# A change to a kernel

A Trainium2 kernel in Tile for eight cores. Each change is traced through the code before it is run; then its result is given, and at the end why.

## The inputs

From the reference program:

~~~python
D_MODEL = 2048
BATCH = 1
SEQ = 256
DEPTH = 2
ROPE_THETA = 10000.0
LN_EPS = 1e-5
RET_HEADS = 4
RET_HEAD_DIM = 256
RET_WIDTH = RET_HEADS * RET_HEAD_DIM
RET_CHUNK = 128
CONV_CHANNELS = D_MODEL - RET_WIDTH
CONV_TAPS = 31
EVEN_IN = 4 * RET_WIDTH + 2 * CONV_CHANNELS
DSA_HEADS = 16
DSA_HEAD_DIM = D_MODEL // DSA_HEADS
DSA_KV_HEADS = 4
IDX_HEADS = 16
IDX_DIM = 64
TOPK_MAX = 256
QUERY_BLOCK = 128
ODD_IN = DSA_HEADS * DSA_HEAD_DIM + 2 * DSA_KV_HEADS * DSA_HEAD_DIM + IDX_HEADS * IDX_DIM + IDX_DIM + IDX_HEADS
N_EXPERTS = 16
N_GROUPS = 4
EXPERTS_PER_GROUP = N_EXPERTS // N_GROUPS
TOP_K = 2
EXPERT_FF = 512
N_EVEN = (DEPTH + 1) // 2
N_ODD = DEPTH // 2
DEEPNORM_ALPHA = (2 * DEPTH) ** 0.25
DEEPNORM_BETA = (8 * DEPTH) ** -0.25
kernel_name = 'hybrid_retention_conformer_dsa_moe'
f32 = jnp.float32
_drawn_inputs = setup_float32
def setup_float32(seed: int = 0) -> dict:
    key = jax.random.key(0)
    ks = jax.random.split(key, 18)
    def nrm(k, shape, scale):
        return jax.random.normal(k, shape, f32) * scale
    return {
        'x': nrm(ks[0], (BATCH, SEQ, D_MODEL), 1.0),
        'even_w_in': nrm(ks[1], (N_EVEN, D_MODEL, EVEN_IN), D_MODEL ** -0.5),
        'even_ret_gn_g': 1.0 + nrm(ks[2], (N_EVEN, RET_WIDTH), 0.02),
        'even_conv_w': nrm(ks[3], (N_EVEN, CONV_TAPS, CONV_CHANNELS), CONV_TAPS ** -0.5),
        'even_conv_b': nrm(ks[4], (N_EVEN, CONV_CHANNELS), 0.02),
        'even_conv_ln_g': 1.0 + nrm(ks[5], (N_EVEN, CONV_CHANNELS), 0.02),
        'even_conv_ln_b': nrm(ks[6], (N_EVEN, CONV_CHANNELS), 0.02),
        'even_w_out': nrm(ks[7], (N_EVEN, D_MODEL, D_MODEL), D_MODEL ** -0.5 * DEEPNORM_BETA),
        'odd_w_in': nrm(ks[8], (N_ODD, D_MODEL, ODD_IN), D_MODEL ** -0.5),
        'odd_w_out': nrm(ks[9], (N_ODD, DSA_HEADS * DSA_HEAD_DIM, D_MODEL), (DSA_HEADS * DSA_HEAD_DIM) ** -0.5 * DEEPNORM_BETA),
        'mix_ln_g': 1.0 + nrm(ks[10], (DEPTH, D_MODEL), 0.02),
        'mix_ln_b': nrm(ks[11], (DEPTH, D_MODEL), 0.02),
        'moe_w_gu': nrm(ks[12], (DEPTH, N_EXPERTS, D_MODEL, 2 * EXPERT_FF), D_MODEL ** -0.5),
        'moe_w_down': nrm(ks[13], (DEPTH, N_EXPERTS, EXPERT_FF, D_MODEL), EXPERT_FF ** -0.5 * DEEPNORM_BETA),
        'ffn_ln_g': 1.0 + nrm(ks[14], (DEPTH, D_MODEL), 0.02),
        'ffn_ln_b': nrm(ks[15], (DEPTH, D_MODEL), 0.02),
        'router_w': nrm(ks[16], (D_MODEL, N_EXPERTS), D_MODEL ** -0.5),
        'router_b': nrm(ks[17], (N_EXPERTS,), 0.01),
    }
def setup_float32(seed=0):
    import zlib
    import numpy as np
    out = dict(_drawn_inputs(seed))
    spreads = {}
    factors = {'even_ret_gn_g': 4.18,
     'even_conv_ln_b': 2.804,
     'even_conv_b': 3.498,
     'even_conv_ln_g': 3.01}
    for name, (base, spread) in spreads.items():
        noise = np.random.default_rng([zlib.crc32(name.encode()), seed]).standard_normal(out[name].shape)
        drawn = base * np.exp(spread * noise) if base else spread * noise
        out[name] = __import__('jax').numpy.asarray(drawn.astype(out[name].dtype))
    for name, factor in factors.items():
        out[name] = (out[name] * factor).astype(out[name].dtype)
    return out
def setup_inputs():
    return {k: jnp.asarray(v).astype(jnp.bfloat16) for k, v in setup_float32(0).items()}
~~~

## The kernel

This version passes the check below.

~~~python
import numpy as np
import ml_dtypes
import concourse.bass as bass
from concourse import mybir
BF = mybir.dt.bfloat16
F32 = mybir.dt.float32
F16 = mybir.dt.float16
ALU = mybir.AluOpType
ACT = mybir.ActivationFunctionType
AX = mybir.AxisListType
ALPHA = 4.0 ** 0.25
EPS = 1e-5
GROUPS = [list(range(8))]
NEG = -1e30
def input_shard_spec():
    return {
        "moe_w_gu": (None, ("core_a", "core_b", "hbm"), None, None),
        "moe_w_down": (None, ("core_a", "core_b", "hbm"), None, None),
        "odd_w_out": (None, ("core_a", "core_b", "hbm"), None),
    }
def _tables():
    t = {}
    f32 = np.float32
    bf = ml_dtypes.bfloat16
    sel = np.zeros((128, 2, 32), f32)
    for R in range(8):
        for p in range(16):
            for b in range(2):
                sel[R * 16 + p, b, b * 16 + p] = 1.0
    i = np.arange(128)
    def rot(n):
        m = np.zeros((n, n), f32)
        for d in range(n // 2):
            m[d + n // 2, d] = -1.0
            m[d, d + n // 2] = 1.0
        return m
    z64 = np.zeros((64, 64), f32)
    rot64 = np.block([[rot(64), z64], [z64, rot(64)]])
    dup = np.concatenate([np.eye(64, dtype=f32)] * 2, 1)
    rotdup = np.concatenate([rot(64)] * 2, 1)
    pad = np.zeros((64, 128), f32)
    selj = np.zeros((128, 128), f32)
    for j in range(4):
        selj[j] = (i // 16) % 4 == j
    t["id"] = np.eye(128).astype(bf)
    t["tb"] = np.concatenate([np.triu(np.ones((128, 128)), 1), sel.reshape(128, 64), rot64,
                              np.concatenate([dup, pad]), np.concatenate([rotdup, pad]), rot(128), selj], 1).astype(bf)
    pos = np.arange(256).astype(f32)
    def cs(half):
        inv = (10000.0 ** (-np.arange(half, dtype=np.float64) / half)).astype(f32)
        ang = pos[:, None] * inv[None, :]
        return np.cos(ang.astype(np.float64)).T.astype(f32), np.sin(ang.astype(np.float64)).T.astype(f32)
    t["rope"] = np.concatenate(cs(128), 1).astype(f32)
    t["rope64"] = np.concatenate([np.tile(m, (2, 1)) for m in cs(64)], 1).astype(f32)
    t["rope32"] = np.concatenate([np.tile(m, (4, 1)) for m in cs(32)], 1).astype(f32)
    blk = ((i[:, None] % 16 == i[None, :] % 16) & (i[:, None] // 64 == i[None, :] // 64)) / 2048.0
    t["tf"] = np.concatenate([blk, np.tile(np.arange(64)[None] - 1000.0, (128, 1))], 1).astype(f32)
    dec = np.zeros((8, 128, 2, 256), f32)
    q = np.arange(256)
    for r in range(8):
        lg = np.log(1.0 - 2.0 ** (-5.0 - (r // 2)))
        for kt in range(2):
            k = kt * 128 + np.arange(128)
            d = q[None, :] - k[:, None]
            dec[r, :, kt, :] = np.where(d >= 0, np.exp(np.maximum(d, 0) * lg), 0.0)
    own = np.zeros((8, 128, 64), f32)
    selh = np.zeros((8, 128, 2), f32)
    cm = np.zeros((8, 32, 256), f32)
    for r in range(8):
        for p in range(16):
            for b in range(2):
                own[r, 16 * r + p, b * 32 + b * 16 + p] = 1.0
        for hh in range(2):
            selh[r, 64 + 2 * r + hh, hh] = 1.0
        for a in range(2):
            for p in range(16):
                T = a * 128 + r * 16 + p
                cm[r, a * 16 + p] = np.where(np.arange(256) <= T, 0.0, NEG)
    t["dec"] = np.concatenate([dec.reshape(8, 128, 512)[:, :, np.r_[0:256, 384:512]], selh], 2).astype(f32)
    t["own"] = own.astype(bf)
    t["cmask"] = cm
    return t
def kernel(tc, ins, outs):
    from contextlib import ExitStack
    with ExitStack() as es:
        es.enter_context(tc.manual_schedule())
        _body(tc, ins, outs, es)
def _body(tc, ins, outs, es):
    from contextlib import ExitStack
    nc = tc.nc
    x = ins["x"][0]
    out = outs[0]
    T = {k: nc.inline_tensor(v, name="tb_" + k) for k, v in _tables().items()}
    cp = es.enter_context(tc.sbuf_pool(name="const", bufs=1))
    wp = es.enter_context(tc.sbuf_pool(name="wts", bufs=13))
    ap_ = es.enter_context(tc.sbuf_pool(name="acts", bufs=1))
    sp = es.enter_context(tc.sbuf_pool(name="small", bufs=2))
    pp = es.enter_context(tc.psum_pool(name="ps", bufs=8))
    p0_open = ExitStack()
    p0 = p0_open.enter_context(tc.sbuf_pool(name="phase0", bufs=1))
    V, S, G, PE = nc.vector, nc.scalar, nc.gpsimd, nc.tensor
    def psum(shape, dt=F32):
        return pp.tile(shape, dt, name="ps", tag="ps")
    flip = [0]
    def evac(o, i):
        flip[0] ^= 1
        if flip[0]:
            V.tensor_copy(o, i)
        else:
            S.copy(o, i)
    def warm(n, rhs):
        ps = psum([128, 512])
        for i in range(n):
            PE.matmul(ps[:], lhsT=ident, rhs=rhs, start=True, stop=True)
    ld = nc.sync.dma_start
    gld = nc.gpsimd.dma_start
    xt = ap_.tile([128, 2, 2048], BF, name="xt", tag="htok")
    for i in range(2):
        for a in range(2):
            ld(out=xt[:, a, i * 1024:(i + 1) * 1024], in_=x[a * 128:(a + 1) * 128, i * 1024:(i + 1) * 1024])
    ident_t = cp.tile([128, 128], BF, name="ident")
    ld(out=ident_t[:], in_=T["id"][:])
    ident = ident_t[:]
    pid = nc.sync.partition_id()
    head = pid // 2
    pidv = nc.vector.partition_id()
    pidg = nc.gpsimd.partition_id()
    def rowb(nm, src, n=128):
        t = p0.tile([128, n], BF, name="rb_" + nm)
        gld(out=t[:], in_=src.broadcast_to([128, n]))
        return t
    cw = p0.tile([31, 128], BF, name="cw")
    gld(out=cw[:], in_=ins["even_conv_w"][0][:, bass.ds(pidg * 128, 128)])
    cb = p0.tile([1, 128], BF, name="cb")
    gld(out=cb[:], in_=ins["even_conv_b"][:, bass.ds(pidg * 128, 128)])
    cl_g = rowb("clg", ins["even_conv_ln_g"][:, bass.ds(pidg * 128, 128)])
    cl_b = rowb("clb", ins["even_conv_ln_b"][:, bass.ds(pidg * 128, 128)])
    gn_g = rowb("gng", ins["even_ret_gn_g"][:, bass.ds(pidg * 128, 128)])
    own = p0.tile([128, 64], BF, name="own")
    gld(out=own[:], in_=T["own"][:].rearrange("r p q -> p r q")[:, bass.ds(pidg, 1)].rearrange("p o q -> p (o q)"))
    stream = []
    def wld(out, in_):
        stream.append((out, in_))
    def pump(n=10 ** 6):
        for o_, i_ in stream[:n]:
            ld(out=o_, in_=i_)
        del stream[:n]
    def hold(ap):
        t = sp.tile([1, 4], ap.dtype, name="hold")
        ld(out=t[:], in_=ap)
    def wseg(src, offs, n, kk=0):
        t = wp.tile([128, 16, 256], BF, name="ring", tag="ring")
        kk = 512 // n
        for c, off in enumerate(offs):
            sl = slice(off, off + n) if isinstance(off, int) else bass.ds(off, n)
            for i in range(0, 16, kk):
                wld(out=t[:, i:i + kk, c * n:(c + 1) * n], in_=src[:, i:i + kk, sl])
        return t
    def wrows(srcs):
        t = wp.tile([128, 2, 2048], BF, name="ring", tag="ring")
        for i, sr in enumerate(srcs):
            for c in range(4):
                wld(out=t[:, i, c * 512:(c + 1) * 512], in_=sr[:, c * 512:(c + 1) * 512])
        return t
    ew = ins["even_w_in"][0].rearrange("(k p) c -> p k c", p=128)
    w_gab = wseg(ew, [pid * 128 + 4096, pid * 128 + 5120], 128)
    w_q = wseg(ew, [head * 256], 256)
    pump()
    rope0 = p0.tile([128, 512], F32, name="rope0")
    ld(out=rope0[:], in_=T["rope"][:])
    rcos, rsin = rope0[:, 0:256], rope0[:, 256:512]
    pump()
    tb = cp.tile([128, 832], BF, name="tb")
    ld(out=tb[:], in_=T["tb"][:])
    tri = tb[:, 0:128]
    sel = tb[:, 128:192].rearrange("p (b m) -> p b m", b=2)
    rot64, dup, rotdup, rot128, selj = (tb[:, o:o + 128] for o in (192, 320, 448, 576, 704))
    w_k = wseg(ew, [head * 256 + 1024], 256)
    pump()
    dec = p0.tile([128, 386], F32, name="dec")
    ld(out=dec[:], in_=T["dec"][:].rearrange("r p q -> p r q")[:, bass.ds(pid, 1)].rearrange("p o q -> p (o q)"))
    selh = cp.tile([128, 2], F32, name="selh")
    w_v = wseg(ew, [head * 256 + 2048], 256)
    w_g = wseg(ew, [pid * 128 + 3072], 128)
    wo = ins["even_w_out"][0]
    w_o0 = wrows([wo[bass.ds(pid * 128 + 1024, 128), :], wo[bass.ds(pid * 128, 128), :]])
    pump()
    tf = cp.tile([128, 192], F32, name="tf")
    ld(out=tf[:], in_=T["tf"][:])
    blk, iota = tf[:, 0:128], tf[:, 128:192]
    rw = cp.tile([128, 16, 16], BF, name="rw")
    ld(out=rw[:], in_=ins["router_w"].rearrange("(c p) e -> p c e", p=128))
    rb = cp.tile([32, 16], BF, name="rb")
    ld(out=rb[:], in_=ins["router_b"][:].unsqueeze(0).broadcast_to([32, 16]))
    def moe_weights(l):
        W = [[{}, []] for e in range(2)]
        for e in range(2):
            gu = ins["moe_w_gu"][l, e].rearrange("(k p) c -> p k c", p=128)
            for c in (0, 2, 1, 3):
                W[e][0][c] = wseg(gu, [c * 256], 256)
        for c in range(2):
            for e in range(2):
                dn = ins["moe_w_down"][l, e].rearrange("(k p) c -> p k c", p=128)
                W[e][1].append(wrows([dn[:, c * 2 + i, :] for i in range(2)]))
        return W
    W0 = moe_weights(0)
    PUMP = [46, 12, 60, 12]
    pump(PUMP.pop(0))
    ones = cp.tile([128, 128], BF, name="ones")
    G.memset(ones[:], 1.0)
    mhalf = cp.tile([128, 2], F32, name="mhalf")
    G.memset(mhalf[:], -0.5)
    u = ap_.tile([128, 286], F16, name="u")
    G.memset(u[:, 0:30], 0.0)
    ident16 = cp.tile([128, 128], F16, name="ident16")
    V.tensor_copy(ident16[:], ident)
    identf = cp.tile([128, 128], F32, name="identf")
    V.tensor_copy(identf[:], ident)
    alphaI = cp.tile([128, 128], F32, name="alphaI")
    V.tensor_scalar(alphaI[:], ident, ALPHA, None, ALU.mult)
    def rstd_of(var_ap, n, eps):
        P = var_ap.shape[0]
        r = sp.tile([128, 2], F32, name="rsr")
        src = var_ap
        if eps is not None:
            v = sp.tile([128, 2], F32, name="rsv")
            V.tensor_scalar(v[:P, :n], var_ap, eps, None, ALU.add)
            src = v[:P, :n]
        G.tensor_tensor(r[:P, :n], src, mhalf[:P, :n], ALU.pow)
        return r
    def silu2(o, h_ap, shape, other=None):
        n = int(np.prod(shape[1:]))
        t = sp.tile([128, 512], F32, name="sg", tag="s2")
        tv = t[:shape[0], :n]
        S.activation(tv, h_ap, ACT.Tanh, scale=0.5)
        if other is None:
            V.scalar_tensor_tensor(o, tv, 1.0, h_ap, ALU.add, ALU.mult)
        else:
            V.scalar_tensor_tensor(tv, tv, 1.0, h_ap, ALU.add, ALU.mult)
            V.scalar_tensor_tensor(o, tv, 0.5, other, ALU.mult, ALU.mult)
    xT = ap_.tile([128, 16, 256], BF, name="xT", tag="xT")
    for g4 in range(4):
        ps = psum([128, 4, 256], BF)
        for c in range(4):
            for a in range(2):
                PE.transpose(ps[:, c, a * 128:(a + 1) * 128], xt[:, a, (g4 * 4 + c) * 128:(g4 * 4 + c + 1) * 128], ident)
        evac(xT[:, g4 * 4:(g4 + 1) * 4, :], ps[:])
    cwf_ps = psum([128, 31], BF)
    PE.transpose(cwf_ps[:], cw[:], ident_t[:31, :31])
    cwT = p0.tile([128, 31], F32, name="cwT")
    V.tensor_copy(cwT[:], cwf_ps[:])
    diag = ap_.tile([128, 32, 128], BF, name="diag", tag="parth")
    for t in range(31):
        if t % 3:
            V.tensor_scalar(diag[:, t, :], ident, cwT[:, t:t + 1], None, ALU.mult)
        else:
            S.activation(diag[:, t, :], ident, ACT.Copy, scale=cwT[:, t:t + 1])
    def projT(w, c0):
        ps = psum([128, 256])
        for k in range(16):
            PE.matmul(ps[:], lhsT=w[:, k, c0:c0 + 128], rhs=xT[:, k, :], start=k == 0, stop=k == 15)
        return ps
    ps_gb = projT(w_gab, 128)
    ps_ga = projT(w_gab, 0)
    sg = sp.tile([128, 512], F32, name="sg", tag="s2")
    S.activation(sg[:, :256], ps_gb[:], ACT.Tanh, scale=0.5)
    V.tensor_scalar(sg[:, :256], sg[:, :256], 0.5, 0.5, ALU.mult, ALU.add)
    V.tensor_tensor(u[:, 30:286], sg[:, :256], ps_ga[:], ALU.mult)
    q1 = projT(w_q, 0)
    ps_cv = psum([128, 2, 128])
    cstat = p0.tile([128, 2, 6], F32, name="cstat")
    cy = p0.tile([128, 2, 128], F32, name="cy")
    for a in range(2):
        for t in range(31):
            PE.matmul(ps_cv[:, a, :], lhsT=u[:, a * 128 + t:a * 128 + t + 128], rhs=diag[:, t, :], start=t == 0, stop=False)
        PE.matmul(ps_cv[:, a, :], lhsT=ones[0:1, :], rhs=cb[:], start=False, stop=True)
    for a in range(2):
        V.bn_stats(cstat[:, a, :], ps_cv[:, a, :])
    S.copy(cy[:], ps_cv[:])
    cst_r = p0.tile([128, 8, 12], F32, name="cstr")
    with tc.collective(replica_groups=GROUPS, shared_outs=[cst_r[:]], sems=1) as cc:
        (s0,) = cc.sems
        inc = cc.remote_dma_broadcast_einops(cst_r[:], cstat[:].rearrange("p a s -> p (a s)"), remote_sem=s0, repeat="R p f -> S p R f")
        cc.wait_inc(s0, inc, acquire=[cst_r[:]])
    def rope_feat(ps1, ps2, nm):
        o = p0.tile([128, 2, 256], F16, name=nm)
        t = [sp.tile([128, 256], F32, name="rt", tag="s1", bufs=4) for _ in range(4)]
        V.tensor_tensor(t[0][:], ps1[:], rcos, ALU.mult)
        V.tensor_tensor(t[3][:], ps1[:], rsin, ALU.mult)
        V.tensor_tensor(t[1][:], ps2[:], rsin, ALU.mult)
        V.tensor_tensor(t[2][:], ps2[:], rcos, ALU.mult)
        V.tensor_tensor(o[:, 0, :], t[0][:], t[1][:], ALU.subtract)
        V.tensor_tensor(o[:, 1, :], t[2][:], t[3][:], ALU.add)
        return o
    q2 = projT(w_q, 128)
    qT = rope_feat(q1, q2, "qT")
    k1, k2 = projT(w_k, 0), projT(w_k, 128)
    kT = rope_feat(k1, k2, "kT")
    vs = p0.tile([128, 2, 256], F16, name="vs")
    for a in range(2):
        ps = psum([128, 256])
        for k in range(16):
            PE.matmul(ps[:], lhsT=xT[:, k, a * 128:(a + 1) * 128], rhs=w_v[:, k, :], start=k == 0, stop=k == 15)
        S.copy(vs[:, a, :], ps[:])
    mixT = p0.tile([128, 2, 256], F16, name="mixT")
    cmv = p0.tile([128, 2, 2], F32, name="cmv")
    cst_v = cst_r[:].rearrange("p r (a s) -> p a r s", a=2)
    cst_c = p0.tile([128, 2, 48], F32, name="cstc")
    for a in range(2):
        V.tensor_copy(cst_c[:, a].rearrange("p (r s) -> p r s", r=8), cst_v[:, a])
    for a in range(2):
        V.bn_aggr(cmv[:, a, :], cst_c[:, a])
    crs = rstd_of(cmv[:, :, 1], 2, EPS)
    gnh = p0.tile([128, 128], F32, name="gnh")
    V.tensor_scalar(gnh[:], gn_g[:], 0.5, None, ALU.mult)
    zc = sp.tile([128, 2, 128], F32, name="cz", tag="s1", bufs=4)
    for a in range(2):
        V.tensor_scalar(zc[:, a], cy[:, a, :], cmv[:, a, 0:1], crs[:, a:a + 1], ALU.subtract, ALU.mult)
    V.tensor_tensor(zc[:], zc[:], cl_g[:].unsqueeze(1).broadcast_to([128, 2, 128]), ALU.mult)
    V.tensor_tensor(zc[:], zc[:], cl_b[:].unsqueeze(1).broadcast_to([128, 2, 128]), ALU.add)
    cvo = p0.tile([128, 2, 128], F16, name="cvo")
    silu2(cvo[:].rearrange("p a d -> p (a d)"), zc[:].rearrange("p a d -> p (a d)"), [128, 256])
    PT = p0.tile([128, 2, 256], F16, name="PT")
    for kt in range(2):
        q0 = kt * 128
        ps = psum([128, 256])
        for f in range(2):
            PE.matmul(ps[:, q0:256], lhsT=kT[:, f, kt * 128:(kt + 1) * 128], rhs=qT[:, f, q0:256], start=f == 0, stop=f == 1)
        V.scalar_tensor_tensor(PT[:, kt, q0:256], ps[:, q0:256], 2.0 ** -10, dec[:, kt * 256:kt * 128 + 256], ALU.mult, ALU.mult)
    ps_g = psum([128, 2, 128])
    for a in range(2):
        for k in range(16):
            PE.matmul(ps_g[:, a, :], lhsT=xT[:, k, a * 128:(a + 1) * 128], rhs=w_g[:, k, :128], start=k == 0, stop=k == 15)
    yps = []
    for a in range(2):
        ps = psum([128, 256])
        for kt in range(a + 1):
            PE.matmul(ps[:], lhsT=PT[:, kt, a * 128:(a + 1) * 128], rhs=vs[:, kt, :], start=kt == 0, stop=kt == a)
        yps.append(ps)
    pt = psum([128, 256], F16)
    for a in range(2):
        PE.transpose(pt[:, a * 128:(a + 1) * 128], cvo[:, a], ident16[:])
    S.mul(mixT[:, 1, :], pt[:], 0.5)
    mv = p0.tile([128, 2, 2], F32, name="rmv")
    sgg = p0.tile([128, 2, 128], F32, name="sgg")
    for a in range(2):
        st = sp.tile([128, 6], F32, name="rst")
        V.bn_stats(st[:], yps[a][:])
        V.bn_aggr(mv[:, a, :], st[:])
    rr = rstd_of(mv[:, :, 1], 2, EPS / 4096.0)
    lnr = ap_.tile([4, 8, 512], BF, name="lnr", tag="xT")
    for m in range(2):
        for i, s_ in enumerate("gb"):
            gld(out=lnr[:, m * 4 + i * 2:m * 4 + i * 2 + 2, :], in_=ins[("mix", "ffn")[m] + "_ln_" + s_].rearrange("l (j f) -> j l f", j=4))
    silu2(sgg[:].rearrange("p a d -> p (a d)"), ps_g[:].rearrange("p a d -> p (a d)"), [128, 256])
    V.tensor_tensor(sgg[:], sgg[:], gnh[:].unsqueeze(1).broadcast_to([128, 2, 128]), ALU.mult)
    hoff = (pidv % 2) * 128
    ro = p0.tile([128, 2, 128], F16, name="ro")
    yn = sp.tile([128, 2, 128], F32, name="ryn", tag="s1", bufs=4)
    pt = psum([128, 256], F16)
    for a in range(2):
        V.scalar_tensor_tensor(yn[:, a], yps[a][:, bass.ds(hoff, 128)], mv[:, a, 0:1], sgg[:, a], ALU.subtract, ALU.mult)
    for a in range(2):
        V.tensor_scalar(ro[:, a], yn[:, a], rr[:, a:a + 1], None, ALU.mult)
    def alloc_part(nm):
        t = ap_.tile([128, 2, 2, 1024], F16, name=nm, tag="parth")
        return [t[:, nh] for nh in range(2)]
    def out_tile(lhs, ws, part, nh, a, n, ps=None, i0=0):
        ps = psum([128, 512]) if ps is None else ps
        c0 = nh * 1024 + n * 512
        for i in range(i0, len(ws)):
            PE.matmul(ps[:], lhsT=lhs[i][:, a * 128:(a + 1) * 128], rhs=ws[i][:, c0:c0 + 512], start=i == 0, stop=i == len(ws) - 1)
        evac(part[nh][:, a, n * 512:(n + 1) * 512], ps[:])
    def out_proj(lhs, ws, part, nh):
        for a in range(2):
            for n in range(2):
                out_tile(lhs, ws, part, nh, a, n)
    def resid(res):
        pss = [psum([128, 256]) for _ in range(2)]
        for f in range(2):
            PE.matmul(pss[f][:], lhsT=alphaI[:], rhs=res[:, f * 256:(f + 1) * 256], start=True, stop=False)
        return pss
    def a2a_ln(part, ps, l, i, nm, dt=F16, hb_first=False):
        rt = ap_.tile([128, 2, 2, 1024], F16, name="recv", tag="recv")
        recv = [rt[:, nh] for nh in range(2)]
        with tc.collective(replica_groups=GROUPS, shared_outs=recv, sems=2) as cc:
            for nh in range(2):
                inc = cc.remote_dma_broadcast_einops(recv[nh], part[nh], remote_sem=cc.sems[nh], rearrange="R (S p) a f -> S (R p) a f", sizes={"S": 8})
            for nh in range(2):
                cc.wait_inc(cc.sems[nh], inc, acquire=[recv[nh]])
        if stream:
            hold(recv[1][0:1, 0, 0:4])
            pump(PUMP.pop(0))
        for nh in range(2):
            for b in range(2):
                for f in range(2):
                    for a in range(2):
                        g = a * 2 + nh
                        c0 = b * 512 + f * 256
                        PE.matmul(ps[f][g * 32:(g + 1) * 32, :], lhsT=sel[:, b, :], rhs=recv[nh][:, a, c0:c0 + 256], start=False, stop=b == 1, tile_position=(0, g * 32))
        mv = sp.tile([128, 2, 2], F32, name="lmv")
        sq = sp.tile([128, 512], F32, name="sq", tag="s2")
        S.activation(sq[:, 0:256], ps[0][:], ACT.Square, accum_out=mv[:, 0, 1:2])
        V.reduce_sum(mv[:, 1, 0:1], ps[1][:], axis=AX.X)
        S.activation(sq[:, 256:512], ps[1][:], ACT.Square, accum_out=mv[:, 1, 1:2])
        V.reduce_sum(mv[:, 0, 0:1], ps[0][:], axis=AX.X)
        p2 = psum([128, 2])
        for f in range(2):
            PE.matmul(p2[:], lhsT=blk, rhs=mv[:, f], start=f == 0, stop=f == 1)
        mm = sp.tile([128, 2], F32, name="lmm")
        V.tensor_copy(mm[:], p2[:])
        ms = sp.tile([128, 1], F32, name="lms")
        V.tensor_tensor(ms[:], mm[:, 0:1], mm[:, 0:1], ALU.mult)
        v = sp.tile([128, 1], F32, name="lv")
        V.scalar_tensor_tensor(v[:], mm[:, 1:2], EPS, ms[:], ALU.add, ALU.subtract)
        r = rstd_of(v[:], 1, None)
        hp = sp.tile([128, 512], F32, name="hp", tag="s2")
        for f in range(2):
            sl = slice(f * 256, f * 256 + 256)
            V.scalar_tensor_tensor(hp[:, sl], ps[f][:], mm[:, 0:1], lt[i][:, l, sl], ALU.subtract, ALU.mult)
        hb = sp.tile([128, 512], dt, name="hb", tag="s3", bufs=3)
        if dt == BF:
            for f in range(2):
                sl = slice(f * 256, f * 256 + 256)
                V.scalar_tensor_tensor(hb[:, sl], hp[:, sl], r[:, 0:1], lt[i][:, 2 + l, sl], ALU.mult, ALU.add)
            return None, hb
        h = ap_.tile([128, 512], F32, name=nm)
        if hb_first:
            V.scalar_tensor_tensor(hb[:], hp[:], r[:, 0:1], lt[i][:, 2 + l], ALU.mult, ALU.add)
        V.scalar_tensor_tensor(h[:], hp[:], r[:, 0:1], lt[i][:, 2 + l], ALU.mult, ALU.add)
        if not hb_first:
            S.copy(hb[:], h[:])
        return h, hb
    GATHER = dict(repeat="R (a j p) f -> S (R p) a j f", sizes={"j": 4, "a": 2})
    def gather_route(h, hb, l):
        ht = ap_.tile([128, 2, 4, 512], F16, name="ht", tag="htok")
        gr = ap_.tile([128, 2, 2], F32, name="gater", tag="gater")
        with tc.collective(replica_groups=GROUPS, shared_outs=[ht[:], gr[:]], sems=2) as cc:
            inc = cc.remote_dma_broadcast_einops(ht[:], hb[:], remote_sem=cc.sems[0], **GATHER)
            gate, ps_r = route(h, hb, l)
            inc2 = cc.remote_dma_broadcast_einops(gr[:], gate[:], remote_sem=cc.sems[1], rearrange="R (a p) (S e) -> S (R p) a e", sizes={"S": 8, "a": 2})
            cc.wait_inc(cc.sems[1], inc2, acquire=[gr[:]])
            cc.wait_inc(cc.sems[0], inc, acquire=[ht[:]])
        if stream:
            hold(ht[0:1, 0, 0, 0:4])
            pump(PUMP.pop(0))
        return ht, gr, ps_r
    def route(h, hb, l):
        hT_ = sp.tile([128, 4, 128], F32, name="rhT", tag="s2")
        hv = hT_[:].rearrange("p c (j a t) -> p a c j t", j=4, a=2)
        for q in range(2):
            pt = psum([128, 256])
            for c in range(2):
                PE.transpose(pt[:, c * 128:(c + 1) * 128], h[:, (q * 2 + c) * 128:(q * 2 + c + 1) * 128], identf[:])
            pv = pt[:].rearrange("p (c a j t) -> p a c j t", c=2, a=2, j=4)
            for a in range(2):
                (V.tensor_copy if q else S.copy)(hv[:, a, q * 2:q * 2 + 2], pv[:, a])
        lg = psum([32, 16])
        n = 0
        for c in range(4):
            for j in range(4):
                PE.matmul(lg[:], lhsT=hT_[:, c, j * 32:(j + 1) * 32], rhs=rwf[:, j * 4 + c, :], start=n == 0, stop=n == 15)
                n += 1
        ps_r = resid(h)
        warm(6, hb[:])
        th = sp.tile([32, 16], F32, name="th")
        S.activation(th[:], lg[:], ACT.Tanh, scale=0.5)
        sl = sp.tile([32, 4, 4], F32, name="sl")
        V.scalar_tensor_tensor(sl[:].rearrange("p g y -> p (g y)"), th[:], 0.5, rbh[:], ALU.mult, ALU.add)
        aff = sp.tile([32, 4, 4], F32, name="aff")
        V.tensor_scalar(aff[:].rearrange("p g y -> p (g y)"), th[:], 0.5, 0.5, ALU.mult, ALU.add)
        gt = sp.tile([32, 4, 4, 4], F32, name="r_gt")
        V.tensor_tensor(gt[:], sl[:].unsqueeze(2).broadcast_to([32, 4, 4, 4]), sl[:].unsqueeze(3).broadcast_to([32, 4, 4, 4]), ALU.is_gt)
        cnt = sp.tile([32, 4, 4], F32, name="r_cnt")
        V.reduce_sum(cnt[:].rearrange("p g y -> p (g y)"), gt[:].rearrange("p g y z -> p (g y) z"), axis=AX.X)
        t2 = sp.tile([32, 4, 4], F32, name="r_t2")
        V.scalar_tensor_tensor(t2[:], cnt[:], 1.5, sl[:], ALU.is_lt, ALU.mult)
        ta = sp.tile([32, 4, 4], F32, name="r_ta")
        V.scalar_tensor_tensor(ta[:], cnt[:], 1.5, aff[:], ALU.is_lt, ALU.mult)
        gs = sp.tile([32, 4], F32, name="r_gs")
        V.reduce_sum(gs[:], t2[:], axis=AX.X)
        gm = sp.tile([32, 1], F32, name="r_gm")
        V.reduce_max(gm[:], gs[:], axis=AX.X)
        mk = sp.tile([32, 4, 4], F32, name="r_mk")
        ws = sp.tile([32, 1], F32, name="r_ws")
        V.scalar_tensor_tensor(mk[:], gs[:].unsqueeze(2).broadcast_to([32, 4, 4]), gm[:, 0:1], ta[:], ALU.is_ge, ALU.mult, accum_out=ws[:])
        wr = sp.tile([32, 1], F32, name="r_wr")
        V.reciprocal(wr[:], ws[:])
        gate = sp.tile([32, 16], F32, name="r_gate")
        V.tensor_scalar(gate[:], mk[:].rearrange("p g y -> p (g y)"), wr[:, 0:1], None, ALU.mult)
        return gate, ps_r
    def moe(ht, gr, W, part):
        m = sp.tile([128, 2, 2], BF, name="m_m")
        V.tensor_scalar(m[:], gr[:], 0.0, None, ALU.is_gt)
        pps = psum([128, 2, 2])
        PE.matmul(pps[:, 0, :], lhsT=tri, rhs=m[:, 0, :], start=True, stop=True)
        PE.matmul(pps[:, 1, :], lhsT=ones[:], rhs=m[:, 0, :], start=True, stop=False)
        PE.matmul(pps[:, 1, :], lhsT=tri, rhs=m[:, 1, :], start=False, stop=True)
        pos = sp.tile([128, 4], F32, name="m_pos")
        V.scalar_tensor_tensor(pos[:], m[:].rearrange("p a e -> p (a e)"), -1000.0, pps[:].rearrange("p a e -> p (a e)"), ALU.mult, ALU.add)
        P = sp.tile([128, 2, 2, 64], BF, name="m_P")
        Pf = P[:].rearrange("p a e s -> p (a e) s")
        V.tensor_tensor(Pf, iota.unsqueeze(1).broadcast_to([128, 4, 64]), pos[:].unsqueeze(2).broadcast_to([128, 4, 64]), ALU.is_equal)
        Pg = sp.tile([128, 2, 128], F16, name="m_Pg")
        V.tensor_tensor(Pg[:].rearrange("p a (e s) -> p (a e) s", e=2), Pf, gr[:].rearrange("p a e -> p (a e)").unsqueeze(2).broadcast_to([128, 4, 64]), ALU.mult)
        Pa = P[:].rearrange("p a e s -> p a (e s)")
        xg = ap_.tile([128, 16, 128], F16, name="m_xg", tag="xT")
        hv = ht[:].rearrange("p a j f -> p a (j f)")
        for c4 in range(4):
            ps = psum([128, 4, 128])
            for c in range(4):
                for a in range(2):
                    PE.matmul(ps[:, c, :], lhsT=hv[:, a, (c4 * 4 + c) * 128:(c4 * 4 + c + 1) * 128], rhs=Pa[:, a, :], start=a == 0, stop=a == 1)
            evac(xg[:, c4 * 4:(c4 + 1) * 4, :], ps[:])
        GT = sp.tile([128, 256], F16, name="m_GT")
        pg = psum([128, 256], F16)
        for a in range(2):
            PE.transpose(pg[:, a * 128:(a + 1) * 128], Pg[:, a, :], ident16[:])
        S.copy(GT[:], pg[:])
        ysb = ap_.tile([128, 2048], F16, name="m_y", tag="m_y")
        acts = []
        for e in range(2):
            gts = W[e][0]
            act = sp.tile([128, 4, 64], F16, name="m_act")
            for hf in range(2):
                pa = psum([128, 2, 64])
                pb = psum([128, 2, 64])
                for ps, c in ((pa, hf), (pb, 2 + hf)):
                    for m2 in range(2):
                        for k in range(16):
                            PE.matmul(ps[:, m2, :], lhsT=gts[c][:, k, m2 * 128:(m2 + 1) * 128], rhs=xg[:, k, e * 64:(e + 1) * 64], start=k == 0, stop=k == 15)
                silu2(act[:, hf * 2:hf * 2 + 2, :].rearrange("p a b -> p (a b)"), pa[:].rearrange("p a b -> p (a b)"), [128, 128], other=pb[:].rearrange("p a b -> p (a b)"))
            acts.append(act)
        dps = {}
        def down(n, ks):
            if n not in dps:
                dps[n] = psum([128, 512])
            for k in ks:
                for e in range(2):
                    dn = W[e][1]
                    PE.matmul(dps[n][e * 64:(e + 1) * 64, :], lhsT=acts[e][:, k, :], rhs=dn[k // 2][:, k % 2, n * 512:(n + 1) * 512], start=k == 0, stop=k == 3, tile_position=(0, e * 64))
            if 3 in ks:
                evac(ysb[:, n * 512:(n + 1) * 512], dps[n][:])
        down(0, (0, 1))
        down(1, (0, 1))
        down(0, (2, 3))
        down(1, (2, 3))
        down(2, range(4))
        out_proj([GT], [ysb], part, 0)
        down(3, range(4))
        out_proj([GT], [ysb], part, 1)
    part = alloc_part("part0")
    lhs, ws = [mixT[:, 1, :], mixT[:, 0, :]], [w_o0[:, 0, :], w_o0[:, 1, :]]
    tiles = [(nh, a, n) for nh in range(2) for a in range(2) for n in range(2)]
    early = {}
    for t in tiles[:5]:
        nh, a, n = t
        early[t] = psum([128, 512])
        PE.matmul(early[t][:], lhsT=lhs[0][:, a * 128:(a + 1) * 128], rhs=ws[0][:, nh * 1024 + n * 512:nh * 1024 + n * 512 + 512], start=True, stop=False)
    xo = ap_.tile([128, 512], F32, name="xo")
    ps = psum([128, 512])
    for g in range(4):
        for b in range(2):
            a, j = g // 2, (g % 2) * 2 + b
            PE.matmul(ps[g * 32:(g + 1) * 32, :], lhsT=own[:, b * 32:(b + 1) * 32], rhs=xt[:, a, j * 512:(j + 1) * 512], start=b == 0, stop=b == 1, tile_position=(0, g * 32))
    S.copy(xo[:], ps[:])
    for a in range(2):
        PE.transpose(pt[:, a * 128:(a + 1) * 128], ro[:, a], ident16[:])
        V.tensor_copy(mixT[:, 0, a * 128:(a + 1) * 128], pt[:, a * 128:(a + 1) * 128])
    for t in tiles:
        nh, a, n = t
        if t in early:
            out_tile(lhs, ws, part, nh, a, n, early[t], 1)
        else:
            out_tile(lhs, ws, part, nh, a, n)
    lt = []
    for i in range(2):
        t = cp.tile([128, 4, 512], BF, name=f"lt{i}")
        for c in range(4):
            ps = psum([128, 512])
            PE.matmul(ps[:], lhsT=selj[0:4, :], rhs=lnr[:, i * 4 + c, :], start=True, stop=True)
            S.copy(t[:, c, :], ps[:])
        lt.append(t)
    rwf = cp.tile([128, 16, 16], F32, name="rwf")
    V.tensor_copy(rwf[:], rw[:])
    rbh = cp.tile([32, 16], F32, name="rbh")
    V.tensor_scalar(rbh[:], rb[:], 0.5, None, ALU.add)
    self_ = cp.tile([128, 2, 32], F32, name="self")
    V.tensor_copy(self_[:], sel)
    V.tensor_copy(selh[:], dec[:, 384:386])
    ps_r = resid(xo)
    warm(2, xt[:, 0, 0:512])
    p0_open.close()
    p1 = es.enter_context(tc.sbuf_pool(name="attn", bufs=1))
    rp32 = p1.tile([128, 512], F32, name="rp32")
    wld(out=rp32[:], in_=T["rope32"][:])
    ow = ins["odd_w_in"][0].rearrange("(k p) c -> p k c", p=128)
    wA = wp.tile([128, 16, 256], BF, name="ring", tag="ring")
    for i in range(4):
        wld(out=wA[:, i * 4:(i + 1) * 4, 128:208], in_=ow[:, i * 4:(i + 1) * 4, 4096:4176])
    for i in range(4):
        wld(out=wA[:, i * 4:(i + 1) * 4, 0:128], in_=ow[:, i * 4:(i + 1) * 4, bass.ds(pid * 128 + 3072, 128)])
    wq1 = wseg(ow, [pid * 256], 256)
    rp64 = p1.tile([128, 512], F32, name="rp64")
    wld(out=rp64[:], in_=T["rope64"][:])
    wkv = wseg(ow, [head * 128 + 2048, head * 128 + 2560], 128)
    cmk = p1.tile([32, 256], F32, name="cmk")
    wld(out=cmk[:], in_=T["cmask"][:].rearrange("r p q -> p r q")[:, bass.ds(pid, 1)].rearrange("p o q -> p (o q)"))
    w_o1 = wrows([ins["odd_w_out"][0][i * 128:(i + 1) * 128, :] for i in range(2)])
    W1 = moe_weights(1)
    h, hb = a2a_ln(part, ps_r, 0, 0, "h0")
    ht, gr, ps_r = gather_route(h, hb, 0)
    part = alloc_part("part1")
    moe(ht, gr, W0, part)
    h, hb = a2a_ln(part, ps_r, 0, 1, "o0", hb_first=True)
    pt = psum([128, 512], F16)
    for c in range(4):
        PE.transpose(pt[:, c * 128:(c + 1) * 128], hb[:, c * 128:(c + 1) * 128], ident16[:])
    hTo = sp.tile([128, 512], F16, name="hTo", tag="s3", bufs=3)
    S.copy(hTo[:], pt[:])
    hT = ap_.tile([128, 8, 512], F16, name="hT", tag="htok")
    with tc.collective(replica_groups=GROUPS, shared_outs=[hT[:]], sems=1) as cc:
        (s,) = cc.sems
        inc = cc.remote_dma_broadcast_einops(hT[:], hTo[:], remote_sem=s, repeat="R p f -> S p R f")
        cc.wait_inc(s, inc, acquire=[hT[:]])
    hold(hT[0:1, 0, 0:4])
    pump()
    ps_r = resid(h)
    warm(5, hb[:])
    hTv = hT[:].rearrange("p R (c a j t) -> p c j a R t", c=4, j=4, a=2)
    def projF(w, c0, M, mid=None):
        ps = psum([128, 256])
        i = 0
        for j in range(4):
            if j == 2 and mid is not None:
                mid()
            for c in range(4):
                PE.matmul(ps[:M, :], lhsT=w[:, j * 4 + c, c0:c0 + M], rhs=hTv[:, c, j], start=i == 0, stop=i == 15)
                i += 1
        return ps
    def rope_sum(o, x_, r_, tab):
        t1 = sp.tile([128, 256], F32, name="rp1", tag="s1", bufs=4)
        t2 = sp.tile([128, 256], F32, name="rp2", tag="s1", bufs=4)
        V.tensor_tensor(t1[:], x_, tab[:, 0:256], ALU.mult)
        V.tensor_tensor(t2[:], r_, tab[:, 256:512], ALU.mult)
        V.tensor_tensor(o, t1[:], t2[:], ALU.add)
    ps_k = projF(wA, 128, 80)
    kx = p1.tile([64, 256], F16, name="kx")
    V.tensor_copy(kx[:], ps_k[:64, :])
    kw = sp.tile([80, 256], F32, name="kw", tag="s1", bufs=4)
    S.copy(kw[:], ps_k[:80, :])
    ps_kd = [psum([128, 256]) for _ in range(2)]
    ps_w = psum([128, 2, 2])
    def kdup():
        for i, m in enumerate((dup, rotdup)):
            PE.matmul(ps_kd[i][:], lhsT=m[0:64, :], rhs=kx[:], start=True, stop=True)
        for a in range(2):
            PE.matmul(ps_w[:, a, :], lhsT=kw[:, a * 128:(a + 1) * 128], rhs=selh[0:80, :], start=True, stop=True)
    ps_q = projF(wA, 0, 128, mid=lambda: kdup())
    qx = p1.tile([128, 256], F16, name="qx")
    S.copy(qx[:], ps_q[:])
    ps_qr = psum([128, 256])
    PE.matmul(ps_qr[:], lhsT=rot64, rhs=qx[:], start=True, stop=True)
    kiT = p1.tile([128, 256], F16, name="kiT")
    rope_sum(kiT[:], ps_kd[0][:], ps_kd[1][:], rp32)
    wi = p1.tile([128, 2, 2], F32, name="wi")
    V.tensor_copy(wi[:], ps_w[:])
    qiT = p1.tile([128, 256], F16, name="qiT")
    rope_sum(qiT[:], ps_q[:], ps_qr[:], rp32)
    ps_q0 = projF(wq1, 0, 128)
    pss = [psum([128, 2, 256]) for hh in range(2)]
    for a in range(2):
        for hh in range(2):
            PE.matmul(pss[hh][:, a, :], lhsT=qiT[hh * 64:(hh + 1) * 64, a * 128:(a + 1) * 128], rhs=kiT[hh * 64:(hh + 1) * 64, :], start=True, stop=True)
    scp = p1.tile([128, 2, 256], F32, name="scp")
    for a in range(2):
        r1 = sp.tile([128, 256], F32, name="scr1", tag="s1", bufs=4)
        S.activation(r1[:], pss[1][:, a, :], ACT.Relu)
        t0 = sp.tile([128, 256], F32, name="sct0", tag="s1", bufs=4)
        V.tensor_scalar(t0[:], pss[0][:, a, :], 0.0, wi[:, a, 0:1], ALU.max, ALU.mult)
        V.scalar_tensor_tensor(scp[:, a, :], r1[:], wi[:, a, 1:2], t0[:], ALU.mult, ALU.add)
    scr = p1.tile([128, 2, 256], F32, name="scr")
    with tc.collective(replica_groups=GROUPS, shared_outs=[scr[:]], sems=1) as cc:
        (s,) = cc.sems
        inc = cc.remote_dma_broadcast_einops(scr[:], scp[:], remote_sem=s, rearrange="R (S p) a f -> S (R p) a f", sizes={"S": 8})
        cc.wait_inc(s, inc, acquire=[scr[:]])
    aqT = p1.tile([128, 2, 256], F16, name="aqT")
    akT = p1.tile([128, 256], F16, name="akT")
    def rot_in(ps, scale):
        x16 = p1.tile([128, 256], F16, name="x16", bufs=3)
        S.activation(x16[:], ps[:], ACT.Copy, scale=scale)
        return x16
    def rot_mm(x16):
        ps = psum([128, 256])
        PE.matmul(ps[:], lhsT=rot128, rhs=x16[:], start=True, stop=True)
        return ps
    x0 = rot_in(ps_q0, 128.0 ** -0.5)
    ps_q1 = projF(wq1, 128, 128)
    x1 = rot_in(ps_q1, 128.0 ** -0.5)
    r0 = rot_mm(x0)
    rope_sum(aqT[:, 0, :], x0[:], r0[:], rp64)
    ps_ak = projF(wkv, 0, 128)
    xk = rot_in(ps_ak, 1.0)
    r1 = rot_mm(x1)
    rope_sum(aqT[:, 1, :], x1[:], r1[:], rp64)
    ps_sc = psum([32, 256])
    for a in range(2):
        PE.matmul(ps_sc[:], lhsT=self_[:, a, :], rhs=scr[:, a, :], start=a == 0, stop=a == 1)
    rk = rot_mm(xk)
    cmk2 = p1.tile([32, 256], F32, name="cmk2")
    V.tensor_scalar(cmk2[:], cmk[:], NEG, None, ALU.add)
    wk = p1.tile([32, 256], F32, name="wk")
    V.tensor_tensor(wk[:], ps_sc[:], cmk[:], ALU.add)
    for i in range(8):
        m8 = sp.tile([32, 8], F32, name="m8")
        V.max(out=m8[:], in_=wk[:])
        V.match_replace(out=wk[:], in_to_replace=m8[:], in_values=wk[:], imm_value=-3e38)
    V.tensor_scalar(wk[:], wk[:], -2e38, -NEG, ALU.is_le, ALU.mult)
    bo = p1.tile([32, 256], BF, name="bo")
    V.tensor_tensor(bo[:], wk[:], cmk2[:], ALU.add)
    bias = p1.tile([128, 2, 256], BF, name="bias")
    with tc.collective(replica_groups=GROUPS, shared_outs=[bias[:]], sems=1) as cc:
        (s,) = cc.sems
        inc = cc.remote_dma_broadcast_einops(bias[:], bo[:], remote_sem=s, repeat="R (a p) f -> S (R p) a f", sizes={"a": 2})
        cc.wait_inc(s, inc, acquire=[bias[:]])
    rope_sum(akT[:], xk[:], rk[:], rp64)
    ps_v = projF(wkv, 128, 128)
    vx = p1.tile([128, 256], F16, name="vx")
    S.copy(vx[:], ps_v[:])
    av = p1.tile([128, 2, 128], F16, name="av")
    pt = psum([128, 2, 128], F16)
    for a in range(2):
        PE.transpose(pt[:, a, :], vx[:, a * 128:(a + 1) * 128], ident16[:])
    S.copy(av[:], pt[:])
    warm(14, vx[:].unsqueeze(1).broadcast_to([128, 2, 256]))
    L = []
    for a in range(2):
        Wd = (a + 1) * 128
        ps = psum([128, 2, Wd])
        for hh in range(2):
            PE.matmul(ps[:, hh, :], lhsT=aqT[:, hh, a * 128:(a + 1) * 128], rhs=akT[:, :Wd], start=hh == 0, stop=False)
        L.append(ps)
    warm(2, akT[:].unsqueeze(1).broadcast_to([128, 2, 256]))
    Ps, oT = [], ap_.tile([128, 2, 256], F16, name="oT")
    for a in range(2):
        Wd = (a + 1) * 128
        PE.matmul(L[a][:], lhsT=ident, rhs=bias[:, a, :Wd].unsqueeze(1).broadcast_to([128, 2, Wd]), start=False, stop=True)
    for a in range(2):
        Wd = (a + 1) * 128
        nm = sp.tile([128, 2], F32, name="anm")
        V.reduce_max(nm[:], L[a][:], axis=AX.X, negate=True)
        Pb = sp.tile([128, 2, 256], F16, name="aP")
        sm = sp.tile([128, 2], F32, name="asm")
        for hh in range(2):
            S.activation(Pb[:, hh, :Wd], L[a][:, hh, :], ACT.Exp, bias=nm[:, hh:hh + 1], accum_out=sm[:, hh:hh + 1])
        Ps.append((Pb, sm))
    part = alloc_part("part2")
    lhs, ws = [oT[:, 0, :], oT[:, 1, :]], [w_o1[:, 0, :], w_o1[:, 1, :]]
    PTs = p1.tile([128, 2, 2, 2, 128], F16, name="aPT")
    for a in range(2):
        Wd = (a + 1) * 128
        Pb, sm = Ps[a]
        ri = sp.tile([128, 2], F32, name="ari")
        V.reciprocal(ri[:], sm[:])
        for hh in range(2):
            V.tensor_scalar(Pb[:, hh, :Wd], Pb[:, hh, :Wd], ri[:, hh:hh + 1], None, ALU.mult)
        pt = psum([128, 2, 2, 128], F16)
        for hh in range(2):
            for st in range(a + 1):
                PE.transpose(pt[:, hh, st, :], Pb[:, hh, st * 128:(st + 1) * 128], ident16[:])
        V.tensor_copy(PTs[:, a, :, :a + 1, :], pt[:, :, :a + 1, :])
    def pv(a):
        po = psum([128, 2, 128])
        for st in range(a + 1):
            PE.matmul(po[:], lhsT=av[:, st, :], rhs=PTs[:, a, :, st, :], start=st == 0, stop=st == a)
        S.copy(oT[:, :, a * 128:(a + 1) * 128], po[:])
    pv(0)
    out_tile(lhs, ws, part, 0, 0, 0)
    pv(1)
    out_tile(lhs, ws, part, 0, 0, 1)
    out_tile(lhs, ws, part, 0, 1, 0)
    out_tile(lhs, ws, part, 0, 1, 1)
    out_proj(lhs, ws, part, 1)
    h, hb = a2a_ln(part, ps_r, 1, 0, "h1")
    ht, gr, ps_r = gather_route(h, hb, 1)
    part = alloc_part("part3")
    moe(ht, gr, W1, part)
    _, hb = a2a_ln(part, ps_r, 1, 1, "o1", BF)
    ht = ap_.tile([128, 2, 4, 512], BF, name="hout", tag="htok")
    ov = out[0].rearrange("(a q) (j f) -> q a j f", a=2, j=4)
    with tc.collective(replica_groups=GROUPS, shared_outs=[ht[:]], sems=2) as cc:
        for i in range(2):
            inc = cc.remote_dma_broadcast_einops(ht[:, :, :, i * 256:(i + 1) * 256], hb[:, i * 256:(i + 1) * 256], remote_sem=cc.sems[i], **GATHER)
        for i in range(2):
            cc.wait_inc(cc.sems[i], inc, acquire=[ht[:, :, :, i * 256:(i + 1) * 256]])
    for i in range(2):
        for a in range(2):
            nc.sync.dma_start(out=ov[:, a, :, i * 256:(i + 1) * 256], in_=ht[:, a, :, i * 256:(i + 1) * 256])
~~~

## The check

Each version is built for the chip and then run in the instruction-level simulator with its race detector on. The run must end, and the outputs must be finite and agree with the reference within bounds. A version can fail by a data race, a semaphore race, a deadlock, NaN or inf, wrong values, a read of memory that it has not written, or a refusal by the build. The simulator fills memory that was never written with NaN and refuses most reads of bytes that still belong to an earlier tile. Tile gives a tile its slot at its first write; tiles of one tag take their slots in the order in which the code first writes them, while other ready work may be reordered; a deadlock over slots is found when the kernel is built. The race detector takes semaphore waits and drains, with what follows from them, as order. Queue order serves between TensorE's matmuls and transposes, except in the row-tile case below; on another engine it does not order a compute instruction's write after an earlier compute instruction's read, whatever the distance. It also counts as data races, when nothing orders them, two engines on one PSUM bank and 32-partition quadrant, reads included; two matmuls from different row tiles of one tiling mode into one bank and quadrant; and two Pool instructions in which different Q7 cores both read or both write the same 16 partitions, the cores being counted from each operand's start partition. A wait on an engine's compute instruction covers its earlier compute instructions. Most reads of SBUF or PSUM bytes last written under another tensor's name are refused, padding included.

## Change 1, to the kernel above

~~~diff
--- before.py
+++ after.py
@@ -99,7 +99,21 @@
     p0_open = ExitStack()
     p0 = p0_open.enter_context(tc.sbuf_pool(name="phase0", bufs=1))
     V, S, G, PE = nc.vector, nc.scalar, nc.gpsimd, nc.tensor
+    rotation = []
+    kept = {}
+    def btile(pool, *args, **kw):
+        if not rotation:
+            return pool.tile(*args, **kw)
+        k = kw["name"] + kw.pop("key", "")
+        if k not in kept:
+            kept[k] = pool.tile(*args, **kw)
+        return kept[k]
     def psum(shape, dt=F32):
+        if rotation and dt == F32:
+            t = rotation.pop(0)
+            rotation.append(t)
+            v = t[:, 0:int(np.prod(shape[1:]))]
+            return v.rearrange("p (a b) -> p a b", a=shape[1]) if len(shape) == 3 else v
         return pp.tile(shape, dt, name="ps", tag="ps")
     flip = [0]
     def evac(o, i):
@@ -204,7 +218,7 @@
                 W[e][1].append(wrows([dn[:, c * 2 + i, :] for i in range(2)]))
         return W
     W0 = moe_weights(0)
-    PUMP = [46, 12, 60, 12]
+    PUMP = [46, 12, 46, 14]
     pump(PUMP.pop(0))
     ones = cp.tile([128, 128], BF, name="ones")
     G.memset(ones[:], 1.0)
@@ -230,7 +244,7 @@
         return r
     def silu2(o, h_ap, shape, other=None):
         n = int(np.prod(shape[1:]))
-        t = sp.tile([128, 512], F32, name="sg", tag="s2")
+        t = btile(sp, [128, 512], F32, name="sg", tag="s2")
         tv = t[:shape[0], :n]
         S.activation(tv, h_ap, ACT.Tanh, scale=0.5)
         if other is None:
@@ -365,16 +379,20 @@
     def alloc_part(nm):
         t = ap_.tile([128, 2, 2, 1024], F16, name=nm, tag="parth")
         return [t[:, nh] for nh in range(2)]
-    def out_tile(lhs, ws, part, nh, a, n, ps=None, i0=0):
+    def out_tile(lhs, ws, part, nh, a, n, ps=None, i0=0, add=False):
         ps = psum([128, 512]) if ps is None else ps
         c0 = nh * 1024 + n * 512
         for i in range(i0, len(ws)):
             PE.matmul(ps[:], lhsT=lhs[i][:, a * 128:(a + 1) * 128], rhs=ws[i][:, c0:c0 + 512], start=i == 0, stop=i == len(ws) - 1)
-        evac(part[nh][:, a, n * 512:(n + 1) * 512], ps[:])
-    def out_proj(lhs, ws, part, nh):
+        o = part[nh][:, a, n * 512:(n + 1) * 512]
+        if add:
+            V.tensor_tensor(o, o, ps[:], ALU.add)
+        else:
+            evac(o, ps[:])
+    def out_proj(lhs, ws, part, nh, add=False):
         for a in range(2):
             for n in range(2):
-                out_tile(lhs, ws, part, nh, a, n)
+                out_tile(lhs, ws, part, nh, a, n, add=add)
     def resid(res):
         pss = [psum([128, 256]) for _ in range(2)]
         for f in range(2):
@@ -498,13 +516,36 @@
         PE.matmul(pps[:, 1, :], lhsT=tri, rhs=m[:, 1, :], start=False, stop=True)
         pos = sp.tile([128, 4], F32, name="m_pos")
         V.scalar_tensor_tensor(pos[:], m[:].rearrange("p a e -> p (a e)"), -1000.0, pps[:].rearrange("p a e -> p (a e)"), ALU.mult, ALU.add)
-        P = sp.tile([128, 2, 2, 64], BF, name="m_P")
+        pcn = psum([128, 2])
+        for a in range(2):
+            PE.matmul(pcn[:], lhsT=ones[:], rhs=m[:, a, :], start=a == 0, stop=a == 1)
+        moe_slots(ht, gr, W, part, pos, 0)
+        cf = sp.tile([1, 1], F32, name="m_cf")
+        V.reduce_max(cf[:], pcn[0:1, :], axis=AX.X)
+        ci = sp.tile([1, 1], mybir.dt.int32, name="m_ci")
+        V.tensor_copy(ci[:], cf[:])
+        cnt = nc.values_load(ci[:], engines=(mybir.EngineType.PE, mybir.EngineType.Activation, mybir.EngineType.DVE), min_val=0, max_val=256)
+        with tc.If(cnt > 64, preferred_fallthrough_block=False):
+            for i in range(5):
+                rotation.append(pp.tile([128, 512], F32, name="ps", tag="ps"))
+            moe_slots(ht, gr, W, part, pos, 64)
+            with tc.If(cnt > 128, preferred_fallthrough_block=False):
+                moe_slots(ht, gr, W, part, pos, 128)
+                moe_slots(ht, gr, W, part, pos, 192)
+            rotation.clear()
+            kept.clear()
+    def moe_slots(ht, gr, W, part, pos, base):
+        if base:
+            p2 = btile(sp, [128, 4], F32, name="m_pos2")
+            V.tensor_scalar(p2[:], pos[:], -float(base), None, ALU.add)
+            pos = p2
+        P = btile(sp, [128, 2, 2, 64], BF, name="m_P")
         Pf = P[:].rearrange("p a e s -> p (a e) s")
         V.tensor_tensor(Pf, iota.unsqueeze(1).broadcast_to([128, 4, 64]), pos[:].unsqueeze(2).broadcast_to([128, 4, 64]), ALU.is_equal)
-        Pg = sp.tile([128, 2, 128], F16, name="m_Pg")
+        Pg = btile(sp, [128, 2, 128], F16, name="m_Pg")
         V.tensor_tensor(Pg[:].rearrange("p a (e s) -> p (a e) s", e=2), Pf, gr[:].rearrange("p a e -> p (a e)").unsqueeze(2).broadcast_to([128, 4, 64]), ALU.mult)
         Pa = P[:].rearrange("p a e s -> p a (e s)")
-        xg = ap_.tile([128, 16, 128], F16, name="m_xg", tag="xT")
+        xg = btile(ap_, [128, 16, 128], F16, name="m_xg", tag="xT")
         hv = ht[:].rearrange("p a j f -> p a (j f)")
         for c4 in range(4):
             ps = psum([128, 4, 128])
@@ -512,16 +553,17 @@
                 for a in range(2):
                     PE.matmul(ps[:, c, :], lhsT=hv[:, a, (c4 * 4 + c) * 128:(c4 * 4 + c + 1) * 128], rhs=Pa[:, a, :], start=a == 0, stop=a == 1)
             evac(xg[:, c4 * 4:(c4 + 1) * 4, :], ps[:])
-        GT = sp.tile([128, 256], F16, name="m_GT")
-        pg = psum([128, 256], F16)
+        GT = btile(sp, [128, 256], F16, name="m_GT")
+        pg = btile(pp, [128, 256], F16, name="ps", tag="ps")
         for a in range(2):
             PE.transpose(pg[:, a * 128:(a + 1) * 128], Pg[:, a, :], ident16[:])
         S.copy(GT[:], pg[:])
-        ysb = ap_.tile([128, 2048], F16, name="m_y", tag="m_y")
+        ysb = btile(ap_, [128, 2048], F16, name="m_y", tag="m_y")
+        add = base > 0
         acts = []
         for e in range(2):
             gts = W[e][0]
-            act = sp.tile([128, 4, 64], F16, name="m_act")
+            act = btile(sp, [128, 4, 64], F16, name="m_act", **({"key": str(e)} if rotation else {}))
             for hf in range(2):
                 pa = psum([128, 2, 64])
                 pb = psum([128, 2, 64])
@@ -546,9 +588,9 @@
         down(0, (2, 3))
         down(1, (2, 3))
         down(2, range(4))
-        out_proj([GT], [ysb], part, 0)
+        out_proj([GT], [ysb], part, 0, add)
         down(3, range(4))
-        out_proj([GT], [ysb], part, 1)
+        out_proj([GT], [ysb], part, 1, add)
     part = alloc_part("part0")
     lhs, ws = [mixT[:, 1, :], mixT[:, 0, :]], [w_o0[:, 0, :], w_o0[:, 1, :]]
     tiles = [(nh, a, n) for nh in range(2) for a in range(2) for n in range(2)]
~~~

### Trace

1. Hunks in order.
- `rotation`, `kept`, `btile`, `psum`: with `rotation` filled, fp32 PSUM requests become views of listed tiles, and `btile` returns one kept tile per name plus key.
- `PUMP`: `[46, 12, 60, 12]` becomes `[46, 12, 46, 14]`, which moves sync-queue loads into tag "ring".
- `silu2`: `sg` (tag "s2") comes through `btile`.
- `out_tile`, `out_proj`: `add=True` makes the evacuation an in-place DVE add into `part`.
- `moe`: a count bank `pcn`, `m_cf`, `m_ci`, `values_load`, and two nested `tc.If`, with five PSUM tiles for the rotation.
- `moe_slots(base)`: the old body, with `m_pos2`, and with `m_P`, `m_Pg`, `m_xg`, `m_GT`, `pg`, `m_y`, `m_act` through `btile`.

2. `btile` and `psum` outside the branch. With `rotation` empty, `pool.tile(*args, **kw)` runs as before, and `key` is added only `if rotation`, so no stray keyword reaches the pool. Under rotation, `[128, 4, 128]` gives `t[:, 0:512]` rearranged to 4 by 128, `[128, 2, 64]` gives 128 columns, and `[128, 512]` a flat view. The later `ps[:]`, `ps[:, c, :]` and `dps[n][e * 64:(e + 1) * 64, :]` are plain slices of such views. The shapes agree.

3. `PUMP`: can the sync queue stop on a ring slot that only the MoE frees? Ring tiles in order: `w_gab`, `w_q`, `w_k`, `w_v`, `w_g`, `w_o0` are 1 to 6, W0 is 7 to 18 (12 tiles of 8 loads, 96), `wA` is 19, `wq1` 20, `wkv` 21, `w_o1` 22, W1 23 to 34. There are 13 slots.
- First pump: 46 loads of W0. At the first `a2a_ln`: 58. At `gather_route`: 104, which is W0's 96, `rp32`, and 7 of `wA`'s 8.
- Tiles 14 to 18 reuse the slots of tiles 1 to 5, and `wA` that of `w_o0`; their readers all precede the first `a2a_ln`.
- The old count of 118 also put `wq1` and half of `wkv` ahead of the MoE, where they wait on W0 readers. Now none does.
- Second `a2a_ln`: 14 more, which are `wA`'s last, `wq1` 8, `rp64`, and 4 of `wkv`, total 118. Those of `wq1` and `wkv` wait for last readers of W0 tiles, which may lie in the branch, but `hold(recv[1]...)` already follows that exchange.
- The final `pump()` issues the rest, including `cmk` and `w_o1`, before their readers. `wA` is complete before `projF(wA, 128, 80)`.
The four pops match the four sites; in layer 1 `stream` is empty. The load order has no cycle.

4. PSUM outside the branch. Two banks of `ps_r` live from `gather_route` to the next `a2a_ln`. `pcn` is read only after `moe_slots(..., 0)`, so it lives through that call and five banks remain. The greatest need there is `pa` and `pb` plus the earlier pair, or `dps[0]`, `dps[1]`, `dps[2]` plus output tiles, whose evacuations do not depend on `pcn`. Five suffice.

5. PSUM inside the branch. Are there enough slots? `ps_r` 2, rotation 5, kept `pg` 1: eight of eight. `pcn` is released by `V.reduce_max(cf[:], pcn[0:1, :]...)`, which precedes `values_load`, and the first body's tiles are released by their evacuations. It fits exactly, with no ninth request: the fp32 calls all hit `rotation`, and `pg` is kept for all trips.

6. Does the rotation overwrite a live view? One body draws 4 views for `xg`, 8 for `pa`/`pb`, 3 for `dps[0..2]`, 4 for `out_proj`, 1 for `dps[3]`, 4 more: 24 in all.
- First trip: `xg` takes 0 to 3; the first pair takes 4 and 0, the next 1 and 2, then 3 and 4, then 0 and 1. `dps[0..2]` take 2, 3, 4; output tiles 0, 1, 2, 3; `dps[3]` 4; then 0, 1, 2, 3.
- Output tile 3 (bank 2) follows the evacuation of `dps[0]`, and `dps[3]` on bank 4 follows that of `dps[2]`.
- Later trips start at 4, 3 and 2 with the same distances.
Each group starts with `start=True`, after the previous reader in program order, and Tile tracks accesses by tile. The PSUM page warns that a second open `first_mm` group in a bank clears the first's bits; no two open groups share a bank and quadrant here, since the two experts write rows 0 to 63 and 64 to 127.

7. Kept SBUF tiles. `m_act` has two slots; the branch takes `m_act0` and `m_act1`, both free once the first body's `down` matmuls end. `m_xg` and `m_y` have one slot each; the earlier tiles' last readers lie in the first body. `sg` uses one of two "s2" slots, and `hp` and `rhT` are finished. In later trips the same tile is rewritten under the same name. All are first written in the outer block, before the inner `If` uses them.

8. Values. For a chosen token `pos` is rank minus 1000, and `iota` is -1000 to -937. With `base` 64 ranks 64 to 127 match; 128 and 192 cover the rest. An unchosen token has a value of at least -192 after the shift, so it never matches. The four bodies cover 256 ranks without overlap. `pcn` sums both halves' masks with bf16 ones into fp32, giving exact counts up to 256; `reduce_max` takes the larger expert, and the int32 cast is exact. Base 0 leaves `add` false, so `part` is written before any add.

9. Operand legality. `V.tensor_tensor(o, o, ps[:], ALU.add)` has one PSUM input, as the PSUM page requires, with fp16 SBUF input and output. It is no reduction. `pcn[0:1, :]` starts at partition 0. No Pool instruction lies in the branch; its work is TensorE, ScalarE and VectorE only, the three engines given to `values_load`.

10. Space. In bytes: ring 106496, `const` 14368, `acts` 46688, `small` 20096, `attn` 21024, total 208672. New: `m_pos2`, `m_cf`, `m_ci`, two slots of 32 each, 192. That gives 208864 against about 212,800. It fits.

11. Ordering around the branch. `part` goes to a remote DMA after `moe`; its last writer is either the first body's evacuation or the conditional add. `W`, `ht` and `gr` have conditional last readers too. These waits must hold on both paths; the semaphores for that are Tile's and their lines are not printed. Cores may branch differently, but the block holds no collective, so a core in the branch only delays its peers.

12. Weighing. Slots, banks, values, bytes and load order all close. The riskiest new access is the eight-bank occupancy in the branch, closed by `reduce_max` reading `pcn` before `values_load`; next is W0's late release, closed by `PUMP`'s 46. What remains is a branch on three engines under a manual schedule, which no printed line contradicts. The forecast is a pass, with a deadlock or a build refusal around the `If` as the remaining risks.

Verdict before the run: it passes the check (chance of passing: 75 in 100).

### Result

The version passed the check.

## Why change 1 passed

A near version deadlocked:

~~~text
concourse.bass_interp.DeadlockException: Deadlock detected!
Tile ps_1409 (needed by I-1408, BassTileConditionalBlock from kernel.py::520) is waiting for a slot of tag 'ps' (without tag= or offset=, a tile's tag is its name) of pool 'ps' (bufs=8); only 2 of that tag's slots are held (by ps_896, ps_897), but this control-flow block can't start until as many are free as its body uses.
If the tiles on a line above must be live at the same time, raise bufs= for their tag or give some of them another tag.
Core 0, ins I-2543, InstRemoteDMABroadcastHostgenTriggerAnt from kernel.py::398 deadlocked waiting for instruction I-1767, InstTensorTensor from kernel.py::381 to complete in instruction I-2543
[cut]
~~~

From that version to this one (the hunks that bear on the fault; 2 others are left out):

~~~diff
--- before.py
+++ after.py
@@ -101,4 +101,12 @@
     V, S, G, PE = nc.vector, nc.scalar, nc.gpsimd, nc.tensor
     rotation = []
+    kept = {}
+    def btile(pool, *args, **kw):
+        if not rotation:
+            return pool.tile(*args, **kw)
+        k = kw["name"] + kw.pop("key", "")
+        if k not in kept:
+            kept[k] = pool.tile(*args, **kw)
+        return kept[k]
     def psum(shape, dt=F32):
         if rotation and dt == F32:
@@ -545,15 +554,15 @@
                     PE.matmul(ps[:, c, :], lhsT=hv[:, a, (c4 * 4 + c) * 128:(c4 * 4 + c + 1) * 128], rhs=Pa[:, a, :], start=a == 0, stop=a == 1)
             evac(xg[:, c4 * 4:(c4 + 1) * 4, :], ps[:])
-        GT = sp.tile([128, 256], F16, name="m_GT")
-        pg = psum([128, 256], F16)
+        GT = btile(sp, [128, 256], F16, name="m_GT")
+        pg = btile(pp, [128, 256], F16, name="ps", tag="ps")
         for a in range(2):
             PE.transpose(pg[:, a * 128:(a + 1) * 128], Pg[:, a, :], ident16[:])
         S.copy(GT[:], pg[:])
-        ysb = ap_.tile([128, 2048], F16, name="m_y", tag="m_y")
+        ysb = btile(ap_, [128, 2048], F16, name="m_y", tag="m_y")
         add = base > 0
         acts = []
         for e in range(2):
             gts = W[e][0]
-            act = sp.tile([128, 4, 64], F16, name="m_act")
+            act = btile(sp, [128, 4, 64], F16, name="m_act", **({"key": str(e)} if rotation else {}))
             for hf in range(2):
                 pa = psum([128, 2, 64])
~~~

The tightest place is PSUM: tag `ps` has `bufs=8`, and two slots stay with the residual tiles `ps_r` until the next `a2a_ln`. The deciding rule comes from the near version's message: a control-flow block "can't start until as many are free as its body uses". So the body may use six.

The passing version uses six: five tiles in `rotation`, plus one fp16 transpose tile from `pg = btile(pp, [128, 256], F16, name="ps", tag="ps")`. `kept` returns that tile again at bases 128 and 192. All fp32 requests in the block reuse the five.

In the near version `pg = psum([128, 256], F16)` misses the `dt == F32` test, so each of the three calls makes another tile: up to eight in all. How the nested arm is counted is not printed, but anything above six cannot fit. The message names only `ps_896` and `ps_897` as holders, likely `ps_r`, so the block waits although six slots are free. `ps_r` is freed only by its last readers in `a2a_ln`. They come after matmuls that read `recv`, and a read of a buffer named in `acquire=` waits for the exchange's count. The send of `part` in that exchange waits for the conditional `InstTensorTensor`: a cycle. Tile finds it while building, so no program reaches a chip.

The trace in hindsight. Step 5 decided it: two residual banks, five rotating and one kept `pg` make eight of eight. It counted real occupancy; the message adds that the whole body's demand must be free before the block starts, and the sum is the same.

Step 6 is false in "Later trips start at 4, 3 and 2": the branch has three trips (bases 64, 128, 192), so the later two start at 4 and 3. With 24 draws per trip over five views, no trip starts at 2.

Step 11 left the waits around the branch to unprinted Tile lines; the pass settles that doubt in the simulator only, and only for the path that the run took. Which path that was is not printed. The kernel before the change, with 64 slots for each expert and no branch, passed the same check, so the branch may not have been taken.

To carry over. When a Tile conditional allocates tiles, count every slot of the tag that its body and nested arms use, including requests that bypass a reuse helper by dtype, against the slots still held by tiles released only after the block.
